# A change to a kernel

A Trainium2 kernel in raw Bass. Each change is traced through the code before it is run; then its result is given, and at the end why.

## The inputs

From the reference program:

~~~python
D_MODEL = 1024
BATCH = 1
SEQ = 1024
DEPTH = 1
DEC_BATCH = 8
DEC_SEQ = 4
PAST_LEN = 8192
PAGE_SIZE = 128
HEAD_DIM = 64
D_A = D_MODEL // 2
N_HEADS_A = D_A // HEAD_DIM
DILATED_PATTERNS = ((128, 1), (512, 4), (2048, 16))
MAX_WINDOW = max(w for w, _ in DILATED_PATTERNS)
BAND_BLOCK = 128
POOL_WINDOWS = (2, 4, 8, 16)
N_POOL_GROUPS = len(POOL_WINDOWS)
D_B = D_MODEL // 4
POOL_GROUP_DIM = D_B // N_POOL_GROUPS
POOL_BUF = max(POOL_WINDOWS) - 1
D_C = D_MODEL // 4
N_HEADS_C = D_C // HEAD_DIM
N_MEM = 256
D_MIX = D_A + D_B + D_C
D_IN = 3 * D_A + D_B + D_C
SPLITS = (D_A, 2 * D_A, 3 * D_A, 3 * D_A + D_B)
N_EXPERT_GROUPS = 4
EXPERTS_PER_GROUP = 8
TOP_K_INNER = 2
D_EXPERT = D_MODEL // 4
DN_ALPHA = (2.0 * DEPTH) ** 0.25
DN_BETA = (8.0 * DEPTH) ** -0.25
LN_EPS = 1e-5
ATTN_SCALE = HEAD_DIM ** -0.5
kernel_name = "hymba_dilated_pool_hmoe_step"
~~~

The reference program's inputs, by name, type and shape:

~~~text
x_prompt: float32 [1, 1024, 1024]
x_sample: float32 [8, 4, 1024]
cache_win_k: float32 [1, 8, 2048, 8, 64]
cache_win_v: float32 [1, 8, 2048, 8, 64]
state_pool: float32 [1, 8, 15, 256]
cache_mem_k: float32 [1, 8, 256, 4, 64]
cache_mem_v: float32 [1, 8, 256, 4, 64]
mem_prompt: float32 [1, 256, 1024]
w_in: float32 [1, 1024, 2048]
w_mem_kv: float32 [1, 1024, 512]
w_pool: float32 [1, 4, 64, 64]
pool_scale: float32 [1, 256]
w_o: float32 [1, 1024, 1024]
ln1_g: float32 [1, 1024]
ln1_b: float32 [1, 1024]
ln2_g: float32 [1, 1024]
ln2_b: float32 [1, 1024]
w_r1: float32 [1, 1024, 4]
b_r1: float32 [1, 4]
w_r2: float32 [1, 4, 1024, 8]
b_r2: float32 [1, 4, 8]
w_gate: float32 [1, 4, 8, 1024, 256]
w_up: float32 [1, 4, 8, 1024, 256]
w_down: float32 [1, 4, 8, 256, 1024]
~~~

## The kernel

This version passes the check below. Parts that the changes do not touch are left out, as marked.

~~~python
from contextlib import ExitStack
import concourse.bass as bass
import numpy as np
from concourse import mybir
F32 = mybir.dt.float32
F32R = mybir.dt.float32r
U32 = mybir.dt.uint32
ALU = mybir.AluOpType
ACT = mybir.ActivationFunctionType
AX = mybir.AxisListType
P = 128
D = 1024
# ... lines 13 to 17 left out
CH = SEQ // P + 1
# ... lines 19 to 33 left out
NEAR = list(range(WB - 512, WB))
# ... lines 35 to 84 left out
def build(nc, I, O):
    ctx = ExitStack()
    with ctx:
        def sem(name):
            return ctx.enter_context(nc.semaphore(name))
        def overlay(name, off, a, b):
            with ExitStack() as place:
                if off:
                    place.enter_context(nc.sbuf_tensor(name + "_before", [P, off], F32))
# ... lines 94 to 107 left out
        PS = ctx.enter_context(nc.psum_tensor("psum", [P, 8 * 512], F32))
        CS = ctx.enter_context(nc.sbuf_tensor("consts", [P, 4 * P + 34 + 2 * CH], F32))
        ST = ctx.enter_context(nc.sbuf_tensor("stats", [P, 420], F32))
        h1_d = nc.dram_tensor("h1_d", [TOK, D], F32, kind="Internal").ap()
        pair_d = nc.dram_tensor("pair_d", [NPAIR, D], F32, kind="Internal").ap()
        def at(off, *dims):
# ... lines 114 to 117 left out
            elif len(dims) == 3:
                v = v.rearrange("p (a b c) -> p a b c", a=dims[0], b=dims[1])
            elif len(dims) == 4:
                v = v.rearrange("p (a b c d) -> p a b c d", a=dims[0], b=dims[1], c=dims[2])
            return v
        def bank(n):
            return PS[:, 512 * n:512 * n + 512]
        ident, tri, ones, iota = (CS[:, P * n:P * n + P] for n in range(4))
        pool_inv = CS[:, 4 * P:4 * P + 34].rearrange("p (a b) -> p a b", a=2)
        tok1 = CS[:, 4 * P + 34:4 * P + 34 + CH]
        valid = CS[:, 4 * P + 34 + CH:4 * P + 34 + 2 * CH]
# ... lines 129 to 169 left out
        MN, DEN, RD = ST[:, 0:96], ST[:, 96:192], ST[:, 192:288]
# ... lines 171 to 196 left out
        s_S, s_min, s_exp = sem("s_S"), sem("s_min"), sem("s_exp")
        s_rd, s_norm = sem("s_rd"), sem("s_norm")
        s_T, s_Td, s_Ta, s_PV, s_OB = sem("s_T"), sem("s_Td"), sem("s_Ta"), sem("s_PV"), sem("s_OB")
# ... lines 200 to 205 left out
        s_ht, s_hte, s_rt = sem("s_ht"), sem("s_hte"), sem("s_rt")
        s_h1d = sem("s_h1d")
        s_M, s_rank, s_oh, s_ohx, s_idx = sem("s_M"), sem("s_rank"), sem("s_oh"), sem("s_ohx"), sem("s_idx")
        s_rx, s_ra = sem("s_rx"), sem("s_ra")
        s_pair, s_flag, s_gv, s_gs = (sem(n) for n in ("s_pair", "s_flag", "s_gv", "s_gs"))
        s_gf = [[sem(f"s_gf{i}_{h}") for h in range(2)] for i in range(4)]
        s_wd = [sem(f"s_wd{i}") for i in range(5)]
        s_gx = [sem(f"s_gx{i}") for i in range(5)]
        s_past = sem("s_past")
        s_wh, s_wl = sem("s_wh"), sem("s_wl")
        s_tp, s_xh, s_xl, s_gu, s_sil, s_av, s_tt, s_at, s_y, s_yd = (
            sem(n) for n in ("s_tp", "s_xh", "s_xl", "s_gu", "s_sil", "s_av", "s_tt", "s_at", "s_y", "s_yd"))
        s_ys = [sem(f"s_ys{i}") for i in range(2)]
        s_gb2 = sem("s_gb2")
        s_yp = [sem(f"s_yp{c}") for c in range(CH)]
        s_zero, s_ysum, s_vsum, s_root = (sem(n) for n in ("s_zero", "s_ysum", "s_vsum", "s_root"))
        s_f1, s_mean2, s_sq2, s_std2, s_fo = (sem(n) for n in ("s_f1", "s_mean2", "s_sq2", "s_std2", "s_fo"))
        s_out = sem("s_out")
        o_pos, o_eb, o_oh, o_ohx, o_idx = (sem(n) for n in ("o_pos", "o_eb", "o_oh", "o_ohx", "o_idx"))
        o_free = sem("o_free")
        o_w, o_g, o_s = sem("o_w"), sem("o_g"), sem("o_s")
# ... lines 227 to 234 stand in the diff
            j = PE_SUM.index(c)
            return PS[:, 1024 * (j % 4):1024 * (j % 4) + 1024]
        def summed(eng, c):
            if c in PE_SUM:
                eng.wait_ge(s_ysum, PE_SUM.index(c) + 1)
            else:
                eng.wait_ge(s_vsum, OWN_SUM.index(c) + 1)
        def overflow(eng):
            eng.wait_ge(s_flag, 1)
            return eng.If(eng.value_load(FLAG[0:1, 0:1], min_val=0, max_val=1) > 0)
        def rows(c):
            return P if c < CH - 1 else SMP
        W_G = {"q": 0, "k": 1, "v": 2, "u": 3, "m": 4}
        W_SLOT = [0, 1, 0, 1, 0]
        proj = []
        def parts(high, low, *ix):
            return tuple(t[(slice(None),) + ix] for t in (high, low))
        def proj_tile(dest3, grp, col):
            sl = W_SLOT[W_G[grp]]
            return [(d, lambda k, c=col, sl=sl: parts(WH[sl], WL[sl], k, slice(c, c + P)),
                     lambda k, a=a, n=n: parts(XH, XL, k, slice(a, a + n)), W_G[grp], s, P, n)
# ... lines 256 to 274 left out
        last_of = {g: max(n for n, t in enumerate(proj) if t[3] == g) for g in range(5)}
# ... lines 276 to 291 left out
        n_first = len(splits)
        for g in (1, 2, 3):
            sl = W_SLOT[g]
            splits += [(s_w[g], 16) + tuple(t[sl][:, k:k + 2, :] for t in (WF, WH, WL)) for k in range(0, KT, 2)]
        splits_of = {g: range(n_first + 4 * (g - 1), n_first + 4 * g) for g in (1, 2, 3)}
        def rounded_part(act, j):
            load, count, full, high, _ = splits[j]
            act.wait_ge(load, count)
            nc.scalar.copy(high, full).then_inc(s_hi, 1)
        def rest(dve, j):
            _, _, full, high, low = splits[j]
            dve.wait_ge(s_hi, j + 1)
            nc.vector.tensor_tensor(low, full, high.bitcast(F32), ALU.subtract).then_inc(s_lo, 1)
        def splits_after(n):
            for g in (2, 3):
                q = n // 2 - (last_of[g - 2] // 2 + 1)
                if 0 <= q < 4:
                    return [splits_of[g][q]]
            return []
        def wo_parts(k):
            return WO[:, k, :], WOH[:, k, :], WOL[:, k, :]
        def cat_parts(c):
# ... lines 314 to 320 stand in the diff
        items = []
        unit_items = []
        for u, (kind, hp, i) in enumerate(units):
            nb = i + 1 if kind == "w" else 2
            unit_items.append(list(range(len(items), len(items) + (nb + 1) // 2)))
            items += [(u, list(range(b0, min(b0 + 2, nb))), nb) for b0 in range(0, nb, 2)]
        NI = len(items)
        on_act = [units[u][0] == "w" or n % 2 == 1 for n, (u, _, _) in enumerate(items)]
        copied = [sum(on_act[m] == on_act[n] for m in range(n + 1)) for n in range(NI)]
        def item_done(eng, n):
            if on_act[n]:
                eng.wait_ge(s_Ta, copied[n])
            else:
                eng.wait_ge(s_Td, copied[n])
        extra = {u: [] for u in range(-1, NU)}
        extra[-1] = [("knew",)]
        sample_steps = ([("pool", j) for j in range(5)] + [("ss", s) for s in range(6)] + [("st", 0, 0), ("st", 0, 1)]
                        + [("ss", 6), ("ss", 7), ("pv", 0, 0), ("pv", 0, 1), ("st", 1, 0), ("st", 1, 1)]
                        + [("pv", 0, 2), ("pv", 0, 3), ("ot", 0)] + [("pv", 1, p) for p in range(4)] + [("ot", 1)])
        for j, e in enumerate(sample_steps):
            extra[32 - len(sample_steps) + j].append(e)
        extra[32].append(("ms",))
# ... lines 343 to 345 left out
        xlist = [e for u in range(-1, NU) for e in extra[u]]
        xnum = {e: n for n, e in enumerate(xlist)}
        xbank = {e: 6 + (u + 1) % 2 for u in range(-1, NU) for e in extra[u]}
        x_before = [sum(len(extra[w]) for w in range(-1, u)) for u in range(NU)]
        ring_user = [e for e in xlist if e[0] in ("ss", "pv", "ms", "mpv")]
        ring_no = {e: n for n, e in enumerate(ring_user)}
# ... lines 352 to 358 left out
        def score_at(u, s):
            return 1024 * (u // 2 % 2) + 512 * s + 256 * (u % 2) if units[u][0] == "c" else 1024 * s
        def to_score(u):
            return [u + 2] if u < W_UNITS - 2 else [v for v in (u + 2, u + 3) if v < NU and u % 2 == 0]
        def to_exp(u):
            return [u + 1] if u < W_UNITS - 1 else [u + 1, u + 2] if u == W_UNITS - 1 else [u + 2] if u + 2 < NU else []
        def load_table(sp, hp):
            if hp >= 2:
                sp.wait_ge(s_min, 2 * 8 * (hp - 1))
            elif hp == 0:
# ... lines 369 to 402 left out
        LX, RL, RS, DOWN = (ST[:, NE * n:NE * n + NE] for n in range(5, 9))
# ... lines 404 to 422 left out
        def _(sp):
            xv = I["xT"].rearrange("(k p) n -> p k n", p=P)
            wv = I["w_in"]
            for k in range(KT):
                sp.dma_start(XF[:, k, :], xv[:, k, :]).then_inc(s_xk[k], 16)
                sp.dma_start(WF[0][:, k, :], wv[0][:, k, :]).then_inc(s_xk[k], 16)
                if k == 1:
                    sp.dma_start(CS[:, :], I["c_small"]).then_inc(s_const, 16)
# ... lines 431 to 446 left out
            for n, e in enumerate(ring_user):
# ... lines 448 to 483 left out
            sp.wait_ge(s_OB, NU)
# ... lines 485 to 528 left out
            for e in range(4, NE):
                for half in range(2):
                    sp.wait_ge(s_gu, 2 * (e - 4) + half + 1)
                    load_gu(sp, e, half)
                if e >= 5:
                    sp.wait_ge(s_y, e - 4)
                    load_dn(sp, e)
            with overflow(sp):
                sp.wait_ge(s_y, NE)
                sp.wait_ge(o_eb, 1)
                with sp.Fori(0, BLOCKS) as b:
                    e = sp.value_load(EB[0:1, bass.ds(b, 1)], min_val=0, max_val=NE - 1)
                    sp.wait_ge(o_free, b + 1)
                    for w, d in (("w_gu", GUF), ("w_down", WD)):
                        sp.dma_start(d[0], I[w][bass.ds(e, 1)].rearrange("o p k n -> p (o k) n")).then_inc(o_w, 16)
                sp.wait_ge(o_s, 16 * BLOCKS)
            with sp.Else():
                sp.nop()
            sp.wait_ge(s_gu, 2 * NE)
            for v, n in (("ln2_g", 0), ("ln2_b", 1)):
                sp.dma_start(GB2[:, n, :], I[v].unsqueeze(0).broadcast_to([P, D])).then_inc(s_gb2, 16)
            sp.wait_ge(s_ys[0], 16 * (NE // 2))
# ... lines 551 to 560 stand in the diff
                sp.wait_ge(s_copy[i], 16 * DB * 2)
        @block.tensor
        def _(pe):
            def mm(out, lhsT, rhs, start, stop):
                return nc.tensor.matmul(out, lhsT, rhs, start=start, stop=stop, skip_group_check=True)
            def product(n, k):
                _, lt, rh, g, _, m, w = proj[n]
                out, l, r = bank(n % 8)[0:m, 0:w], lt(k), rh(k)
                if g == 4:
                    return mm(out, l, r, k == 0, k == KT - 1)
                mm(out, l[0], r[0], k == 0, False)
                mm(out, l[0], r[1], False, False)
                return mm(out, l[1], r[0], False, k == KT - 1)
            def busy(out, a, b, n):
                for _ in range(n):
                    mm(out, a, b, True, True)
            pe.wait_ge(s_dve, 1)
            busy(bank(7)[:, 0:P], at(51856, P), at(51856, P), 12)
            for k in range(KT):
                for n in range(8):
                    pe.wait_ge(s_lo, 2 + n % 3 if k == 0 else 2 * k + 4)
                    last = product(n, k)
# ... lines 583 to 597 left out
            def scores(u):
                kind, hp, i = units[u]
                if u and units[u - 1][0] == "w":
                    pe.wait_ge(s_min, 2 * u)
                if u >= W_UNITS + 4 and u % 2 == 0:
                    pe.wait_ge(s_exp, 2 * (u - 2))
                width = P * (i + 1) if kind == "w" else N_MEM
                for a in range(0, width, 512):
                    w = min(512, width - a)
                    for s in range(2):
                        h = slice(64 * s, 64 * s + 64)
                        q = (QT if kind == "w" else QC)[h, hp, i * P:i * P + P]
                        k = (KTT if kind == "w" else KM)[h, hp, a:a + w]
                        o = score_at(u, s) + a
                        last = mm(PS[:, o:o + w], q, k, True, True)
                        if a + w == width:
                            last.then_inc(s_S, 1)
            def transposes(n):
# ... lines 616 to 621 left out
                for j, kb in enumerate(blocks):
                    for s in range(2):
                        last = nc.tensor.transpose(b[:, (2 * j + s) * P:(2 * j + s) * P + P], SP[(u % 3) * 2 + s][:, kb * P:kb * P + P], ident)
                last.then_inc(s_T, 1)
            def values(n):
                u, blocks, nb = items[n]
                kind, hp, i = units[u]
# ... lines 629 to 634 left out
                for j, kb in enumerate(blocks):
                    for s in range(2):
                        c = (2 * hp + s) * HD
                        v = (V if kind == "w" else VM)[:, kb, c:c + HD]
                        last = mm(b[64 * s:64 * s + 64, 0:P], v, PTB[n % 4][:, 2 * j + s, :], kb == 0, kb == nb - 1)
                last.then_inc(s_PV, 1)
            def x_step(e, u):
# ... lines 642 to 647 left out
                if e[0] == "knew":
                    for m in range(4):
                        last = nc.tensor.transpose(bx[0:SMP, m * P:m * P + P], KTT[:, m, SEQ:TOK], ident)
                elif e[0] == "pool":
# ... lines 652 to 662 left out
                elif e[0] == "ss":
# ... lines 664 to 675 left out
                elif e[0] == "st":
                    _, g, hf = e
                    pe.wait_ge(s_srd, 1 + g)
                    for j in range(4):
                        t = 4 * hf + j
                        m = P if t < NVT else SMP
                        last = nc.tensor.transpose(bx[0:m, j * P:j * P + P], SS[:, g, t * P:t * P + m], ident)
                elif e[0] == "pv":
# ... lines 684 to 693 left out
                elif e[0] in ("ot", "mo"):
                    for hp in range(4):
                        last = nc.tensor.transpose(bx[:, hp * P:hp * P + P], OA[:, hp * P:hp * P + P], ident)
                elif e[0] == "ms":
# ... lines 698 to 703 left out
                elif e[0] == "mt":
                    pe.wait_ge(s_srd, 3)
                    for t in range(2):
                        last = nc.tensor.transpose(bx[:, t * P:t * P + P], PMS[:, t * P:t * P + P], ident)
# ... lines 708 to 720 left out
            for u in range(NU):
                for v in to_score(u):
# ... lines 723 to 730 left out
            pe.wait_ge(s_OB, NU)
            def mix(c, n, ks):
# ... lines 733 to 736 left out
                o = PS[0:m, 1024 * (c % 2) + 512 * n:1024 * (c % 2) + 512 * n + 512]
# ... lines 738 to 750 left out
            def h1_transposes(c):
                pe.wait_ge(s_h1, c + 1)
                m = rows(c)
                for hf in range(2):
                    if c >= 1:
                        pe.wait_ge(s_hte, 2 * (c - 1) + hf + 1)
                    for j in range(4):
                        k = 4 * hf + j
                        last = nc.tensor.transpose(bank(4 + hf)[:, j * P:j * P + m], H1[0:m, c, k * P:k * P + P], ident[0:m, 0:m])
                    last.then_inc(s_ht, 1)
            def router(c):
# ... lines 762 to 764 left out
                elif c < CH - 1:
# ... lines 766 to 770 left out
            def rank(c):
                pe.wait_ge(s_M, c + 1)
                m = rows(c)
                if 1 <= c < CH - 1:
                    pe.wait_ge(s_oh, 2 * c)
                o = ranks(c)
                mm(o, tri[0:m, 0:m], RM[c % 2][0:m, :], True, False)
                mm(o, ones[:, 0:m], RMP[c % 3], False, True).then_inc(s_rank, 1)
            def positions(c):
                m = rows(c)
                pe.wait_ge(s_oh, 2 * c + 1)
                mm(bank(2)[:, 0:NE], OH[2 * c][0:m, :], RVT[0][0:m, c, :], c == 0, c == CH - 1)
                pe.wait_ge(s_oh, 2 * c + 2)
                mm(bank(2)[:, 0:2 * NE].rearrange("p (a e) -> p a e", a=2), OH[2 * c + 1][0:m, :],
                   RVT[1][0:m, c, :].unsqueeze(1).broadcast_to([m, 2, NE]), False, c == CH - 1).then_inc(s_ohx, 1)
            def gates(c):
                m = rows(c)
                for k in range(2):
                    last = mm(bank(7)[:, 320:320 + NE], OH[2 * c + k][0:m, :], RVG[k][0:m, c, :],
                              c == 0 and k == 0, c == CH - 1 and k == 1)
                return last
            first, second = range(0, 2), range(2, KT)
            for c in range(CH):
                mix(c, 0, first)
                if c >= 2:
                    rank(c - 2)
                mix(c, 0, second)
                if c:
                    h1_transposes(c - 1)
                mix(c, 1, first)
                if c:
                    router(c - 1)
                mix(c, 1, second)
            rank(CH - 2)
            pe.wait_ge(s_r, CH - 1)
            for c in range(CH - 2):
                positions(c)
            pe.wait_ge(s_hte, 2 * (CH - 1))
            busy(bank(4), ident, CS[:, 0:4 * P], 4)
# ... lines 810 to 824 stand in the diff
                pe.wait_ge(s_gx[e % 5], 16 * (e // 5 + 1))
                if e:
                    pe.wait_ge(s_xl, 2 * e)
                for hf in range(2):
                    for j in range(4):
                        k = 4 * hf + j
                        last = nc.tensor.transpose(bank(hf)[:, j * P:j * P + CAP], XG[e % 5][0:CAP, k * P:k * P + P], ident[0:CAP, 0:CAP])
                    last.then_inc(s_tp, 1)
            def gate_up(e):
                pe.wait_ge(s_xl, 2 * e + 2)
                if e >= 2:
                    pe.wait_ge(s_av, e - 1)
                o = bank(2 + e % 2)[0:CAP, :]
                xh, xl, wh, wl = XGH[e % 2], XGL[e % 2], GUH[e % 2], GUL[e % 4]
                for k in range(KT):
                    if k % 2 == 0:
                        pe.wait_ge(s_wl, 4 * e + k // 2 + 1)
                    mm(o, xh[:, k, :], wh[:, k, :], k == 0, False)
                    mm(o, xh[:, k, :], wl[:, k, :], False, False)
                    last = mm(o, xl[:, k, :], wh[:, k, :], False, k == KT - 1)
                    if k % 4 == 3:
                        last.then_inc(s_gu, 1)
            def active_transposes(e):
# ... lines 848 to 850 left out
                for f in range(2):
                    last = nc.tensor.transpose(bank(6)[:, f * P:f * P + CAP], ACTV[e % 2][0:CAP, f * P:f * P + P], ident[0:CAP, 0:CAP])
# ... lines 853 to 871 left out
            with overflow(pe):
                pe.wait_ge(s_yd, 2 * NE)
                with pe.Fori(0, BLOCKS) as b:
# ... lines 875 to 877 left out
                    pe.wait_ge(o_g, b * 16 + 16)
                    for hf in range(2):
                        for j in range(4):
                            k = 4 * hf + j
                            last = nc.tensor.transpose(bank(hf)[:, j * P:j * P + P], XG[0][:, k * P:k * P + P], ident)
                        last.then_inc(o_tp, 1)
                    pe.wait_ge(o_w, b * 32 + 32)
                    pe.wait_ge(o_xgt, b * 2 + 2)
                    for n in range(4):
                        for k in range(KT):
                            last = mm(bank(2)[:, n * P:n * P + P], GUF[0][:, k, n * P:n * P + P], OXGT[:, k, :], k == 0, k == KT - 1)
                    last.then_inc(o_gu, 1)
                    pe.wait_ge(o_at, b + 1)
                    for n in range(2):
                        for f in range(2):
                            last = mm(bank(4 + n), AT[0][:, f, :], WD[0][:, f, 512 * n:512 * n + 512], f == 0, f == 1)
                    last.then_inc(o_y, 1)
            with pe.Else():
                pe.nop()
            pe.wait_ge(s_yd, 2 * NE)
            busy(bank(6), ident, CS[:, 0:4 * P], 20)
            for j, c in enumerate(PE_SUM):
# ... lines 900 to 906 stand in the diff
                    last = mm(o, ident[0:m, 0:m], YP[c][0:m, 1, 512 * n:512 * n + 512], False, True)
                last.then_inc(s_ysum, 1)
        @block.scalar
        def _(act):
            for j in range(splits_of[1][-1] + 1):
                rounded_part(act, j)
            for n in range(1, NPROJ, 2):
                act.wait_ge(s_proj, n + 1)
                proj_out(n, lambda to, src: nc.scalar.activation(to, src, ACT.Copy, scale=proj[n][4])).then_inc(s_pe_a, 1)
                for j in splits_after(n):
                    rounded_part(act, j)
            def evac(n):
                if on_act[n]:
                    act.wait_ge(s_T, n + 1)
                    transposed_out(act, nc.scalar.copy, n).then_inc(s_Ta, 1)
            def exps(u, s):
# ... lines 923 to 929 stand in the diff
                src = sp[:, 0:w] if kind == "w" else PS[:, score_at(u, s):score_at(u, s) + w]
                nc.scalar.activation(sp[:, 0:w], src, ACT.Exp, scale=-1.0, bias=MN[:, x:x + 1],
                                     accum_out=DEN[:, x:x + 1]).then_inc(s_exp, 1)
            def x_act(e):
                if e in (("ss", 3), ("ss", 7)):
                    g = e[1] // 4
                    act.wait_ge(s_smin, g + 1)
                    nc.scalar.activation(SS[:, g, 0:NK + SMP], SS[:, g, 0:NK + SMP], ACT.Exp, scale=-1.0,
                                         bias=SMN[:, g:g + 1], accum_out=SDEN[:, g:g + 1]).then_inc(s_sexp, 1)
                if e == ("ms",):
                    act.wait_ge(s_smin, 3)
                    nc.scalar.activation(PMS, bank(xbank[e])[:, 0:N_MEM], ACT.Exp, scale=-1.0,
                                         bias=SMN[:, 2:3], accum_out=SDEN[:, 2:3]).then_inc(s_sexp, 1)
            def o_out(u):
                kind, hp, i = units[u]
                act.wait_ge(s_PV, unit_items[u][-1] + 1)
                if (kind, hp, i) in (("w", 2, 0), ("c", 0, 0)):
                    act.wait_ge(s_xp, xnum[("pool", 4) if kind == "w" else ("pv", 1, 3)] + 1)
                nc.scalar.copy(CAT[:, hp + (0 if kind == "w" else 6), i * P:i * P + P], bank(6 + u % 2)[:, 0:P]).then_inc(s_OB, 1)
            def wo_rounded(k):
                act.wait_ge(s_wo[k // 4], 16)
                full, high, _ = wo_parts(k)
                nc.scalar.copy(high, full).then_inc(s_hi, 1)
            exps(0, 0)
            exps(0, 1)
            for u in range(NU):
                mine, kind = unit_items[u], units[u][0]
                small = len(mine) == 1
                if small and kind == "w":
                    for v in to_exp(u):
                        for s in range(2):
                            exps(v, s)
                for j, n in enumerate(mine):
                    evac(n)
                    if j == 0 and u:
                        o_out(u - 1)
                    for s in range(2):
                        if not small and j == min(2 * s, len(mine) - 1):
                            exps(u + 1, s)
                if u == W_UNITS - 1:
                    for s in range(2):
# ... lines 971 to 984 stand in the diff
                act.wait_ge(s_xe, len(xlist))
                full, high, _ = cat_parts(c)
                nc.scalar.copy(high, full).then_inc(s_hi, 1)
            cat_rounded(0)
            for k in range(WO_EARLY, KT):
                wo_rounded(k)
            for c in range(1, 4):
                cat_rounded(c)
            def h1t_copy(c):
                m = rows(c)
                for hf in range(2):
                    act.wait_ge(s_ht, 2 * c + hf + 1)
                    if c >= 1:
                        act.wait_ge(s_rt, c)
                    nc.scalar.copy(H1T[:, 4 * hf:4 * hf + 4, 0:m],
                                   bank(4 + hf).rearrange("p (j n) -> p j n", j=4)[:, :, 0:m]).then_inc(s_hte, 1)
            def exponents(c0, c1):
                c = slice(c0, c1)
                turn = 2 if c1 == CH else 0
                act.wait_ge(s_rx, turn + 1)
                nc.scalar.activation(L1[:, c, :], L1[:, c, :], ACT.Exp).then_inc(s_ra, 1)
# ... lines 1006 to 1046 left out
                    act.wait_ge(s_y, e - 1)
                nc.scalar.copy(AT[e % 2][:, :, 0:CAP], bank(6)[:, 0:2 * P].rearrange("p (a n) -> p a n", a=2)[:, :, 0:CAP]).then_inc(s_at, 1)
            weights_rounded(1)
            exponents(CH - 1, CH)
            tokens_rounded(0)
            for e in range(NE):
                if e:
                    active_out(e - 1)
                silu(e)
                if e + 1 < NE:
                    tokens_rounded(e + 1)
                if e + 2 < NE:
                    weights_rounded(e + 2)
            active_out(NE - 1)
            with overflow(act):
                with act.Fori(0, BLOCKS) as b:
                    for hf in range(2):
                        act.wait_ge(o_tp, b * 2 + (hf + 1))
                        nc.scalar.copy(OXGT[:, 4 * hf:4 * hf + 4, :], bank(hf).rearrange("p (j n) -> p j n", j=4)).then_inc(o_xgt, 1)
                    act.wait_ge(o_gu, b + 1)
                    nc.scalar.activation(OSIL.rearrange("p a n -> p (a n)"), bank(2)[:, 0:256], ACT.Silu).then_inc(o_sil, 1)
# ... lines 1068 to 1083 stand in the diff
            step = Steps(dve, s_dve)
            V_ = nc.vector
            step(V_.memset(at(51856, P), 0.0))
            step(V_.memset(EPSC, EPS))
            step(V_.memset(UP[:, :, 0:UH], 0.0))
            for j in range(splits_of[1][-1] + 1):
                rest(dve, j)
            for n in range(0, NPROJ, 2):
                dve.wait_ge(s_proj, n + 1)
                proj_out(n, lambda to, src: V_.tensor_scalar(to, src, proj[n][4], None, ALU.mult)).then_inc(s_pe_d, 1)
                for j in splits_after(n):
                    rest(dve, j)
            proj_done(dve, NPROJ - 1)
            def mins(u, s):
                kind, hp, i = units[u]
                x = 2 * u + s
                ps = PS[:, score_at(u, s):]
                if kind == "w":
                    dve.wait_ge(s_S, x + 1)
                    if i == 0:
                        dve.wait_ge(s_tb[hp % 2], 32 * (hp // 2 + 1))
                    if u >= 3 and s == 0:
                        dve.wait_ge(s_T, unit_items[u - 3][-1] + 1)
# ... lines 1107 to 1116 stand in the diff
                    transposed_out(dve, V_.tensor_copy, n).then_inc(s_Td, 1)
            def divided(u, s):
                kind, hp, i = units[u]
                w = P * (i + 1) if kind == "w" else N_MEM
                x = 2 * u + s
                if kind == "c" and s == 0:
                    return
                first = x if kind == "w" else x - 1
                dve.wait_ge(s_exp, x + 1)
                V_.reciprocal(RD[:, first:x + 1], DEN[:, first:x + 1]).then_inc(s_rd, x + 1 - first)
                dve.wait_ge(s_rd, x + 1)
# ... lines 1128 to 1140 stand in the diff
                step(V_.reciprocal(SRD[:, g:g + 1], SDEN[:, g:g + 1]))
                V_.tensor_scalar(p[:, 0:w], p[:, 0:w], SRD[:, g:g + 1], None, ALU.mult).then_inc(s_srd, 1)
            def x_out(e):
                x = xnum[e]
                dve.wait_ge(s_xp, x + 1)
                bx = bank(xbank[e])
                if e[0] == "knew":
                    V_.tensor_copy(KN[0:SMP, :], bx[0:SMP, :]).then_inc(s_xe, 1)
                elif e[0] == "pool":
                    if e[1] < 4:
                        t, hf = e[1] // 2, e[1] % 2
                        V_.tensor_scalar(CAT[:, 4 + t, 512 * hf:512 * hf + 512], bx, PSC[:, t:t + 1], None, ALU.mult).then_inc(s_xe, 1)
                    else:
                        step(V_.tensor_scalar(CAT[:, 4, SEQ:TOK], bx[:, 0:SMP], PSC[:, 0:1], None, ALU.mult))
                        V_.tensor_scalar(CAT[:, 5, SEQ:TOK], bx[:, SMP:2 * SMP], PSC[:, 1:2], None, ALU.mult).then_inc(s_xe, 1)
                elif e[0] == "ss":
                    g, kc = e[1] // 4, e[1] % 4
                    if e[1] == 0:
                        dve.wait_ge(s_bias, 16)
                        dve.wait_ge(s_pool, 3)
                        dve.wait_ge(s_store, 16 * (6 + 2 * DB))
                    if kc < 3:
                        V_.tensor_tensor(SS[:, g, kc * KC:kc * KC + KC], bx[:, 0:KC], SBIAS[:, kc * KC:kc * KC + KC], ALU.add).then_inc(s_xe, 1)
                    else:
# ... lines 1165 to 1167 left out
                        V_.tensor_reduce(SMN[:, g:g + 1], SS[:, g, 0:NK + SMP], AX.X, ALU.min).then_inc(s_smin, 1)
                        pending.append((g, NK + SMP, SS[:, g, :]))
                elif e[0] == "st":
# ... lines 1171 to 1176 left out
                elif e[0] == "pv":
# ... lines 1178 to 1181 left out
                elif e[0] == "ot":
# ... lines 1183 to 1189 left out
                elif e[0] == "ms":
                    V_.tensor_reduce(SMN[:, 2:3], bx[:, 0:N_MEM], AX.X, ALU.min).then_inc(s_smin, 1)
# ... lines 1192 to 1194 left out
                elif e[0] == "mt":
                    V_.tensor_copy(PTM.rearrange("p a b -> p (a b)"), bx[:, 0:2 * P]).then_inc(s_xe, 1)
                elif e[0] == "mpv":
                    V_.tensor_copy(OA, bx).then_inc(s_xe, 1)
                else:
                    for o in range(2):
                        for hp in range(2):
                            for s in range(2):
                                r = slice(64 * s, 64 * s + 64)
                                last = V_.tensor_copy(
                                    CAT[r, 6 + hp, SEQ:TOK].rearrange("p (j o t) -> p o j t", o=2, t=DT)[:, o],
                                    bx[r, (2 * o + hp) * P:(2 * o + hp) * P + P].rearrange("p (j o h t) -> p o h j t", j=4, o=2, t=DT)[:, o, 2 * hp + s])
                    last.then_inc(s_xe, 1)
            pending = []
            for e in extra[-1]:
                x_out(e)
            for u in range(2):
                for s in range(2):
                    mins(u, s)
            for s in range(2):
                divided(0, s)
            for u in range(NU):
                for e in pending:
                    normalise(*e)
# ... lines 1219 to 1230 stand in the diff
                    evac(n)
                    for v in to_score(u):
                        for s in range(2):
                            if j == min(2 * s, len(mine) - 1):
                                mins(v, s)
                    for s in range(2):
                        if u + 1 < NU and j == min(2 * s + 1, len(mine) - 1):
                            divided(u + 1, s)
                for e in extra[u]:
                    x_out(e)
            def cat_rest(c):
                full, high, low = cat_parts(c)
                dve.wait_ge(s_hi, len(splits) + (KT if c else WO_EARLY) + c + 1)
                V_.tensor_tensor(low, full, high.bitcast(F32), ALU.subtract).then_inc(s_lo, 1)
            cat_rest(0)
            for k in range(WO_EARLY, KT):
                full, high, low = wo_parts(k)
                dve.wait_ge(s_hi, len(splits) + 1 + k + 1)
                V_.tensor_tensor(low, full, high.bitcast(F32), ALU.subtract).then_inc(s_wor, 1)
            for c in range(1, 4):
                cat_rest(c)
            def first_norm(c):
# ... lines 1253 to 1257 left out
                V_.scalar_tensor_tensor(x, x, ALPHA, PS[0:m, 1024 * (c % 2):1024 * (c % 2) + 1024], ALU.mult, ALU.add).then_inc(s_r, 1)
# ... lines 1259 to 1271 left out
            def chosen(c):
# ... lines 1273 to 1281 left out
                step(V_.tensor_reduce(p, g4, AX.X, ALU.max))
# ... lines 1283 to 1285 left out
                step(V_.tensor_reduce(a, rl, AX.X, ALU.max))
                step(V_.scalar_tensor_tensor(rs, rl, a, down_, ALU.is_equal, ALU.mult))
                step(V_.tensor_reduce(p, rs, AX.X, ALU.max))
                step(V_.tensor_scalar(first, rs, p, None, ALU.is_equal))
                step(V_.scalar_tensor_tensor(rl, first, -2.0 * MASKED, rl, ALU.mult, ALU.add))
                step(V_.tensor_reduce(b, rl, AX.X, ALU.max))
                step(V_.scalar_tensor_tensor(rs, rl, b, down_, ALU.is_equal, ALU.mult))
                step(V_.tensor_reduce(p, rs, AX.X, ALU.max))
# ... lines 1294 to 1325 left out
            def gate_values(c0, c1):
# ... lines 1327 to 1330 left out
                step(V_.tensor_reduce(p_, L1[:, c, :], AX.X, ALU.add))
# ... lines 1332 to 1356 left out
            empty, pair = RS, RL
            step(V_.tensor_scalar(empty, bank(2)[:, 0:NE], 0.0, 1e6, ALU.is_equal, ALU.mult))
            V_.scalar_tensor_tensor(IDX[:, 0:NE], bank(2)[:, 0:NE], -1.0, empty, ALU.add, ALU.add).then_inc(s_idx, 1)
            def gates_out():
# ... lines 1361 to 1363 left out
                step(V_.tensor_reduce(NB[:, 0:1], CNT, AX.X, ALU.max))
# ... lines 1365 to 1385 left out
            step(V_.tensor_scalar(pair, bank(2)[:, NE:2 * NE], 0.0, float(TOK), ALU.is_gt, ALU.mult))
            step(V_.scalar_tensor_tensor(pair, bank(2)[:, 0:NE], -1.0, pair, ALU.add, ALU.add))
            V_.tensor_tensor(IDX[:, NE:2 * NE], pair, empty, ALU.add).then_inc(s_pair, 1)
# ... lines 1389 to 1401 left out
            with overflow(dve):
# ... lines 1403 to 1419 left out
                ostep(V_.tensor_reduce(RX[:, 0, 0:BLOCKS] if BLOCKS <= NE else RX.rearrange("p c e -> p (c e)")[:, 0:BLOCKS], OTMP, AX.X, ALU.add))
# ... lines 1421 to 1424 left out
                for k in range(2):
                    ostep(V_.tensor_tensor(RX, RE[k], OPRE[0].unsqueeze(1).broadcast_to([P, CH, NE]), ALU.mult))
                    ostep(V_.tensor_reduce(m1, RX, AX.X, ALU.add))
# ... lines 1428 to 1442 left out
                        if n >= 4:
                            dve.wait_ge(o_ohx, b * 2 * CH + (n - 3))
                        V_.tensor_scalar(OOH[n % 4], iota, OPOS[:, n % 2, n // 2:n // 2 + 1], None, ALU.is_equal).then_inc(o_oh, 1)
                    dve.wait_ge(o_ohx, b * 2 * CH + 2 * CH)
                    bstep(V_.tensor_copy(OLF, bank(1)[:, 0:4]), 2)
                    bstep(V_.tensor_scalar(OPRE[0][:, 0:2], OLF[:, 0:2], 0.0, 1e6, ALU.is_equal, ALU.mult), 3)
                    bstep(V_.scalar_tensor_tensor(OPRE[0][:, 0:2], OLF[:, 0:2], -1.0, OPRE[0][:, 0:2], ALU.add, ALU.add), 4)
                    bstep(V_.tensor_copy(OLI, OPRE[0][:, 0:2]), 5)
                    dve.sem_inc(o_idx, 1)
                    dve.wait_ge(o_sil, b + 1)
                    V_.tensor_tensor(AT[0].rearrange("p a n -> p (a n)"), OSIL.rearrange("p a n -> p (a n)"),
                                     bank(2)[:, 256:512], ALU.mult).then_inc(o_at, 1)
                    dve.wait_ge(o_y, b + 1)
                    for n in range(2):
                        h = slice(512 * n, 512 * n + 512)
                        V_.scalar_tensor_tensor(YS[0][:, h], bank(4 + n), OLF[:, 2:3], XG[0][:, h], ALU.mult, ALU.add).then_inc(o_yd, 1)
            with dve.Else():
                dve.nop()
            dve.wait_ge(s_gb2, 32)
            step(V_.tensor_scalar(GB2[:, 0, :], GB2[:, 0, :], ALPHA / 2, None, ALU.mult))
            def own_sum(c):
# ... lines 1464 to 1474 stand in the diff
            G = nc.gpsimd
            wv = I["w_in"]
            proj_done(pool, last_of[0])
            G.dma_start(WF[0], wv[2]).then_inc(s_w[2], 16)
            proj_done(pool, last_of[1])
            G.dma_start(WF[1], wv[3]).then_inc(s_w[3], 16)
            proj_done(pool, last_of[2])
            G.dma_start(WF[0], I["w_mem_kv"]).then_inc(s_w[4], 16)
            G.dma_start(MT, I["memT"]).then_inc(s_mem, 16)
            proj_done(pool, n_x - 1)
            pool.wait_ge(s_state, 48)
            pool.wait_ge(s_dve, 3)
            pool.wait_ge(s_const, 16)
            def sums(u, a, b, n, ap):
                step(G.tensor_tensor(ap(a, 0, 1, n), ap(u, 0, 1, n), ap(u, 0, 0, n - 1), ALU.add))
                step(G.tensor_tensor(ap(b, 0, 3, n), ap(a, 0, 3, n), ap(a, 0, 1, n - 2), ALU.add))
                step(G.tensor_tensor(ap(a, 1, 7, n), ap(b, 1, 7, n), ap(b, 1, 3, n - 4), ALU.add))
                step(G.tensor_tensor(ap(b, 1, 15, n), ap(a, 1, 15, n), ap(a, 1, 7, n - 8), ALU.add))
            def prompt_ap(x, t0, lo, hi):
                return x[:, t0:2, lo:hi]
            def sample_ap(x, t0, lo, hi):
# ... lines 1496 to 1612 left out
def kernel(**inputs):
# ... lines 1614 to 1617 left out
    ins = {n: nc.dram_tensor(n, a.shape, F32, kind="ExternalInput").ap() for n, a in arrays.items()}
    outs = {n: nc.dram_tensor("out_" + n, s, F32, kind="ExternalOutput").ap() for n, s in _OUT.items()}
# ... lines 1620 to 1622 left out
~~~

## The check

Each version is built for the chip and then run in the instruction-level simulator with its race detector on. The run must end, and the outputs must be finite and agree with the reference within bounds. A version can fail by a data race, a semaphore race, a deadlock, NaN or inf, wrong values, a read of memory that it has not written, or a refusal by the build. The simulator fills memory that was never written with NaN and refuses most reads of bytes that still belong to an earlier tile.

## Change 1, to the kernel above

~~~diff
--- before.py
+++ after.py
@@ -227,8 +227,10 @@
         o_tp, o_xgt, o_gu, o_sil, o_at, o_y, o_yd = (sem(n) for n in
                                                            ("o_tp", "o_xgt", "o_gu", "o_sil", "o_at", "o_y", "o_yd"))
         block = ctx.enter_context(nc.Block())
-        OWN_SUM = (0, 1, 2, 5, 8)
-        PE_SUM = [c for c in range(CH) if c not in OWN_SUM]
+        LAST = [CH - 1] + list(range(CH - 1))
+        OWN_SUM = (8, 0, 1, 2, 5)
+        PE_SUM = [c for c in LAST if c not in OWN_SUM]
+        turn_of = {c: j for j, c in enumerate(LAST)}
         def row_sum(c):
             if c in OWN_SUM:
                 return YP[c][:, 0, :]
@@ -314,7 +316,7 @@
             m = rows(c)
             blocks = (t[:, D * c:D * c + KT * m].rearrange("p (k n) -> p k n", k=KT) for t in (CATH, CATL))
             return (CAT[:, :, c * P:c * P + m],) + tuple(blocks)
-        WO_SPLIT_AT = {40: 0, 42: 1, 44: 2, 46: 3}
+        WO_SPLIT_AT = {39: 0, 41: 1, 43: 2, 45: 3}
         WO_EARLY = len(WO_SPLIT_AT)
         units = [("w", hp, i) for hp in range(4) for i in (0, 7, 1, 6, 2, 5, 3, 4)] + [("c", hp, i) for hp in range(2) for i in range(8)]
         NU, W_UNITS = len(units), 32
@@ -551,10 +553,10 @@
             sp.wait_ge(s_ys[1], 16 * (NE // 2))
             pr = pair_d.rearrange("(k n) d -> n k d", k=2)
             sp.wait_ge(s_y, NE)
-            for c in range(CH):
+            for c in LAST:
                 sp.dma_start(YP[c][0:rows(c), :, :], pr[c * P:c * P + rows(c), :, :]).then_inc(s_yp[c], 16)
-            for c in range(CH):
-                sp.wait_ge(s_fo, c + 1)
+            for c in LAST:
+                sp.wait_ge(s_fo, turn_of[c] + 1)
                 sp.dma_start(O["y"][c * P:c * P + rows(c), :], RF[c][0:rows(c), :]).then_inc(s_out, 16)
             sp.wait_ge(s_out, 16 * CH)
             for i in range(2):
@@ -810,15 +812,15 @@
             h1_transposes(CH - 1)
             router(CH - 1)
             positions(CH - 2)
+            busy(bank(4), ident, CS[:, 0:4 * P], 6)
+            rank(CH - 1)
+            positions(CH - 1)
             pe.wait_ge(s_gv, 1)
             for c in range(CH - 1):
                 gates(c)
-            rank(CH - 1)
-            positions(CH - 1)
             counts = bank(7)[:, CH * NE:CH * NE + NE]
             mm(counts, ones, RMP[(CH - 1) % 3], False, False)
             mm(counts, ones[0:SMP, :], RM[(CH - 1) % 2][0:SMP, :], False, True)
-            busy(bank(4), ident, CS[:, 0:4 * P], 3)
             pe.wait_ge(s_gv, 2)
             gates(CH - 1).then_inc(s_gs, 1)
             def gather_transposes(e):
@@ -900,7 +902,7 @@
                 m = rows(c)
                 pe.wait_ge(s_yp[c], 16)
                 if j >= 4:
-                    pe.wait_ge(s_f1, PE_SUM[j - 4] + 1)
+                    pe.wait_ge(s_f1, turn_of[PE_SUM[j - 4]] + 1)
                 for n in range(2):
                     o = row_sum(c)[0:m, 512 * n:512 * n + 512]
                     mm(o, ident[0:m, 0:m], YP[c][0:m, 0, 512 * n:512 * n + 512], True, False)
@@ -923,7 +925,7 @@
                 kind, hp, i = units[u]
                 w = P * (i + 1) if kind == "w" else N_MEM
                 x = 2 * u + s
-                act.wait_ge(s_min, x + 1 if kind == "w" else 4 * (u // 2) + 4)
+                act.wait_ge(s_min, x + 1 if kind == "w" else 2 * u + 2)
                 sp = SP[(u % 3) * 2 + s]
                 if kind == "c":
                     act.wait_ge(s_T, unit_items[u - 3][-1] + 1)
@@ -971,14 +973,14 @@
                         exps(u + 2, s)
                 for e in extra[u]:
                     x_act(e)
+                if kind == "c":
+                    for v in to_exp(u):
+                        for s in range(2):
+                            exps(v, s)
                 if u in WO_SPLIT_AT:
                     act.wait_ge(s_S, 2 * 32)
                     act.wait_ge(s_store, 16 * (6 + 2 * DB))
                     wo_rounded(WO_SPLIT_AT[u])
-                if kind == "c":
-                    for v in to_exp(u):
-                        for s in range(2):
-                            exps(v, s)
             o_out(NU - 1)
             def cat_rounded(c):
                 act.wait_ge(s_OB, NU)
@@ -1068,16 +1070,16 @@
             with act.Else():
                 act.nop()
             nc.scalar.activation(MV2[:, 3, 3:4], EPSC, ACT.Sqrt).then_inc(s_root, 1)
-            for c in range(CH):
+            for t, c in enumerate(LAST):
                 m = rows(c)
                 r, mu, sq, std = row_sum(c)[0:m, :], MV2[0:m, c, 0:1], MV2[0:m, c, 1:2], MV2[0:m, c, 2:3]
                 summed(act, c)
-                if c:
-                    act.wait_ge(s_sq2, c)
+                if t:
+                    act.wait_ge(s_sq2, t)
                 nc.scalar.activation(SPARE[0:m, :], r, ACT.Identity, scale=-1.0 / D, accum_out=mu).then_inc(s_mean2, 1)
-                act.wait_ge(s_mean2, c + 1)
+                act.wait_ge(s_mean2, t + 1)
                 nc.scalar.activation(SPARE[0:m, :], r, ACT.Square, bias=mu, accum_out=sq).then_inc(s_sq2, 1)
-                act.wait_ge(s_sq2, c + 1)
+                act.wait_ge(s_sq2, t + 1)
                 nc.scalar.activation(std, sq, ACT.Sqrt, scale=ALPHA ** 2 / 4 / D, bias=EPSC[0:m, :]).then_inc(s_std2, 1)
         @block.vector
         def _(dve):
@@ -1107,10 +1109,10 @@
                     w = P * (i + 1)
                     V_.tensor_tensor_reduce(SP[(u % 3) * 2 + s][:, 0:w], ps[:, 0:w], TB[hp % 2][s][:, SEQ - w:SEQ],
                                             1.0, 3e38, ALU.add, ALU.min, MN[:, x:x + 1]).then_inc(s_min, 1)
-                elif u % 2 == 0 and s == 0:
-                    dve.wait_ge(s_S, x + 4)
-                    four = PS[:, score_at(u, 0):score_at(u, 0) + 1024].rearrange("p (s a n) -> p s a n", s=2, a=2)
-                    V_.tensor_reduce(MN[:, x:x + 4].rearrange("p (a s) -> p s a", s=2), four, AX.X, ALU.min).then_inc(s_min, 4)
+                elif s == 0:
+                    dve.wait_ge(s_S, 4 * (u // 2) + 4)
+                    pair = PS[:, score_at(u - u % 2, 0):score_at(u - u % 2, 0) + 1024].rearrange("p (s a n) -> p s a n", s=2, a=2)
+                    V_.tensor_reduce(MN[:, x:x + 2], pair[:, :, u % 2, :], AX.X, ALU.min).then_inc(s_min, 2)
             def evac(n):
                 if not on_act[n]:
                     dve.wait_ge(s_T, n + 1)
@@ -1128,13 +1130,15 @@
                 for y in range(first, x + 1):
                     p = SP[(u % 3) * 2 + y % 2][:, 0:w]
                     V_.tensor_scalar(p, p, RD[:, y:y + 1], None, ALU.mult).then_inc(s_norm, 1)
-            def normalised(c):
+            def normalised(c, between=None):
                 m = rows(c)
                 r, out, mu, std = row_sum(c)[0:m, :], RF[c][0:m, :], MV2[0:m, c, 0:1], MV2[0:m, c, 2:3]
-                dve.wait_ge(s_std2, c + 1)
+                dve.wait_ge(s_std2, turn_of[c] + 1)
                 step(V_.reciprocal(std, std))
                 V_.scalar_tensor_tensor(out, r, mu, GB2[0:m, 0, :], ALU.add, ALU.mult).then_inc(s_f1, 1)
-                dve.wait_ge(s_f1, c + 1)
+                if between is not None:
+                    own_sum(between)
+                dve.wait_ge(s_f1, turn_of[c] + 1)
                 V_.scalar_tensor_tensor(out, out, std, GB2[0:m, 1, :], ALU.mult, ALU.add).then_inc(s_fo, 1)
             def normalise(g, w, p):
                 dve.wait_ge(s_sexp, g + 1)
@@ -1219,12 +1223,14 @@
                 pending.clear()
                 mine = unit_items[u]
                 if u >= W_UNITS:
-                    for v in to_score(u):
-                        for s in range(2):
-                            mins(v, s)
+                    ahead = to_score(u)
+                    if ahead:
+                        mins(ahead[0], 0)
                     for s in range(2):
                         if u + 1 < NU:
                             divided(u + 1, s)
+                    if ahead:
+                        mins(ahead[1], 0)
                     evac(mine[0])
                     mine = []
                 for j, n in enumerate(mine):
@@ -1464,11 +1470,10 @@
                 dve.wait_ge(s_yp[c], 16)
                 y = YP[c][0:rows(c)]
                 V_.tensor_tensor(y[:, 0, :], y[:, 0, :], y[:, 1, :], ALU.add).then_inc(s_vsum, 1)
+            own_sum(8)
             own_sum(0)
-            for c in range(CH):
-                if c + 1 in OWN_SUM:
-                    own_sum(c + 1)
-                normalised(c)
+            for c in LAST:
+                normalised(c, {8: 1, 0: 2, 3: 5}.get(c))
         @block.gpsimd
         def _(pool):
             step = Steps(pool, s_pl)
~~~

### Trace

1. The hunks, in order.
   - `LAST`, `OWN_SUM`, `PE_SUM`, `turn_of`: final norm order becomes 8, 0..7.
   - `WO_SPLIT_AT`: 39, 41, 43, 45.
   - SP tail: `YP` loads and `y` stores in `LAST` order, waits on `s_fo`.
   - PE: `rank(8)` and `positions(8)` move before `s_gv` and `gates`; the bank 4 `busy` moves up, 3 to 6.
   - PE sums: `s_f1` index through `turn_of`.
   - ACT `exps`: wait on `s_min` is now `2u+2` for kind "c".
   - ACT unit loop: "c" exps go before the WO rounding.
   - ACT final norm: counts by `t`.
   - DVE `mins`: one unit per reduce, `s_min` +2.
   - DVE `normalised`: optional `own_sum` between its two passes.
   - DVE "c" loop: one min before `divided`, one after.
   - DVE tail: new order.

2. Final order. CH = 1024/128+1 = 9, so `LAST` = 8,0,1,...,7. `PE_SUM` = [3,4,6,7], the same list as before. Banks are 0-1, 2-3, 4-5, 6-7, and `j >= 4` is never true, so the `s_f1` wait is not emitted.

3. Does `s_vsum` follow `OWN_SUM`? DVE issues `own_sum(8)`, `own_sum(0)`, then 1 inside `normalised(8)`, 2 inside `normalised(0)`, 5 inside `normalised(3)`. That is 8,0,1,2,5, matching `(8, 0, 1, 2, 5)`. ACT at chunk 5 waits for `s_vsum` 5, which is emitted three turns before DVE needs `s_std2` 7. No cycle. `own_sum` is defined later in the same function, but the first call comes after the definition.

4. Norm semaphores. For chunk 8, t=0: Identity raises `s_mean2` to 1, Square raises `s_sq2` to 1, Sqrt raises `s_std2` to 1; DVE waits `turn_of[8]+1` = 1. For chunk 3, t=4: ACT waits `s_sq2` 4 before reusing `SPARE`, and DVE waits `s_std2` 5. For chunk 7, t=8: all counts are 9. SP waits `s_fo` in the same order. `own_sum(1)` writes only `YP[1]` between the passes of chunk 8; `dve.wait_ge(s_f1, turn_of[c] + 1)` still separates the second pass from the first. The placement of `RF` is left out; no printed line shows a dependence on chunk order.

5. Router move: can `rank(8)` damage an accumulation in bank 7? `gates(0)` opens with start=True and clears the bits of its bank. Formerly `rank(8)`, also start=True, ran inside the gates group; now it precedes it, which only removes an interleaving. `ranks(c)` is left out, but `positions(8)` waits `s_oh` 18, so DVE has produced both masks from the rank before any gate is written. `counts` still follows `gates(0)`, whose start cleared bank 7, so its start=False overwrites on first touch.

6. Could this deadlock? `positions(8)` needs DVE's masks of chunk 8. The previous order also needed them before `gates(8)` and `s_gs`, so DVE cannot need the final gates first. The only thing now delayed is `gates(0..7)`, whose result is marked by that same `s_gs`. As for `busy(bank(4))`, `h1_transposes(8)` fills bank 4 and ACT copies it; the wait in `router` is left out, yet `positions(8)` depends on chunk 8's logits only later than `busy`. An unread bank 4 would need `router(8)` to run before its `H1T` operand exists; the printed lines do not show this, and nothing points to it.

7. `WO_SPLIT_AT`: `s_hi` is still raised in order k=0..3 before `cat_rounded(0)`, so `len(splits) + WO_EARLY + 1` still counts rightly. At u=39 ACT keeps the waits on `s_S` 64 and `s_store`. The load behind `s_wo[0]` is in left-out lines. The shift is one unit, and `exps(41)` is now issued ahead of the rounding.

8. `mins` by unit. At u=30 `to_score` gives [32,33]; with s=0 both run, with s=1 neither does. Unit 32: waits `s_S` 68, reads banks 0 and 1, columns 0:256 of each, writes `MN[64:66]`, `s_min` 66. Unit 33: waits 68, reads columns 256:512, writes `MN[66:68]`, `s_min` 68. The view `pair[:, :, u % 2, :]` is [128,2,256], reduced to [128,2]: s order matches x, x+1. At u=44 the list is [46,47], ending at `s_min` 96. At u=46 and odd u it is empty, guarded by `if ahead`.

9. Readers of `s_min`: `exps(32)` waits 66, `exps(33)` 68, `exps(47)` 96. PE waits `2u` only behind window units, up to 64. PE overwrites banks 0 and 1 in `scores(36)` after `s_exp` 68; `exps(33)` itself waited for `s_min` 68, so both reduces are finished. No read-against-write hazard.

10. Cycle over the new DVE order? At even u=40: `mins(42)` waits `s_S` 88, needing `scores(42)` after `s_exp` 80, that is exps of units below 40. `divided(41)` waits `s_exp` 84, at x=83; `exps(41)` was issued by ACT at u=39 and needs `s_min` 84, given by `mins(41)` at DVE u=38. Then `mins(43)` gives 88, used by `exps(43)` at ACT u=41. No wait points forward.

11. Same bank, two engines: `exps(32,0)` may read bank 0 from `s_min` 66 on, while DVE reduces unit 33 out of banks 0 and 1. The old wait of 68 kept them apart. Nothing orders them now. The Trainium skill's PSUM page says two engines reading one bank and quadrant together collide on silicon, reads included. The bytes are disjoint columns and neither access writes, so as a memory race there is no conflicting pair. Against PE's writes the bank remains guarded: both reduces wait `4 * (u // 2) + 4`. Whether the simulator reports read against read is not shown by any printed line, so this remains an open risk.

12. Weighing. Counts, orders and shapes all close. The riskiest new access is the unit 33 reduce beside `exps(32)`; its values are protected by `dve.wait_ge(s_S, 4 * (u // 2) + 4)` and PE's `s_exp` wait, and only a read-read bank check would refuse it. The forecast is a narrow pass, with a bank conflict as the main alternative.

Verdict before the run: it passes the check (chance of passing: 60 in 100).

### Result

The version failed with a data race.

~~~text
PsumBankConflict: PSUM bank conflict (core 0): Activation READ(psum) and the earlier DVE READ(psum) both use PSUM bank 0, partitions 0-31, and nothing orders them: the earlier instruction is DVE instruction #390 and engine Activation is only synchronized with DVE instructions through #386.
Prior Instruction I-8308 : DVE TensorReduce out=[dt.float32@stats_set+74:[[420, 128], [1, 2]]] in=[dt.float32@psum_set+256:[[4096, 128], [512, 2], [1, 256]]] op=AluOpType.min axis=AxisListType.X  update:S[s_min]+=2
Current Instruction I-6680 : ACT Activation wait:S[s_T]>=82 out=[dt.float32@back_set+8448:[[24960, 128], [1, 256]], dt.float32@stats_set+168:[[420, 128], [1, 1]]] in=[dt.float32@psum_set:[[4096, 128], [1, 256]], dt.float32@stats_set+72:[[420, 128], [1, 1]], -1, 0] func=ActivationFunctionType.Exp  update:S[s_exp]++1
~~~

## Trying a fix

Step 11 found it: `exps(32, 0)`, I-6680, reads PSUM bank 0 after DVE #386, while unit 33's reduce I-8308, DVE #390, reads columns 256:512. Every "c" exp must wait for its pair's second `s_min` increment; restoring that one wait keeps the split reduces.

~~~diff
--- before.py
+++ after.py
@@ -926,5 +926,5 @@
                 w = P * (i + 1) if kind == "w" else N_MEM
                 x = 2 * u + s
-                act.wait_ge(s_min, x + 1 if kind == "w" else 2 * u + 2)
+                act.wait_ge(s_min, x + 1 if kind == "w" else 4 * (u // 2) + 4)
                 sp = SP[(u % 3) * 2 + s]
                 if kind == "c":
~~~

`exps(32)` and `exps(33)` now wait for 68, after both reduces; later reuse of the banks is held by PE's `s_exp` wait. The new risk is a cycle, but `divided(41)` needs `exps(41)`, whose count of 84 is reached at DVE unit 38, before `mins(43)` gives 88. Chunk 8's earlier turn and bank 4's `busy` could hide a second fault, since `RF` and `router` rest on left-out lines. A pass is likely. Chance of passing: 82 in 100.

The patched version passed the check.

The run confirms that the restored wait ends the reported conflict; no chip run was made. The message is misread: "`exps(32, 0)`, I-6680" is `exps(36, 0)`, since `stats+72` is x = 72, and "unit 33's reduce" with `stats+74` is unit 37's. The cure gives up the Exp of an even unit running beside the divide and the second reduce that DVE issues after that unit's own reduce; for `exps(36, 0)` these are `divided(35, 1)` and `mins(37, 0)`.

## Why change 1 failed

The order of events is at `u` = 34 on DVE. `mins(36, 0)` brings `s_min` to 74, which was all that `2 * u + 2` asked of `exps(36, 0)`. DVE then issues the three compute instructions of `divided(35, 1)`, and after them the reduce of `mins(37, 0)`, which brings `s_min` to 76. No wait put that reduce before or after the Exp.

The rule comes from the message and from the Trainium skill's PSUM page: two engines may not use one bank and quadrant at once, reads and disjoint columns included. Before the change, one reduce covered both units and added 4, and the Exp waited for `4 * (u // 2) + 4` = 76, so DVE had finished with the bank.

By that page, a real overlap on a chip raises `PSUM_COLLISION` and mostly gives colliding reads wrong data; no chip run is shown.

The trace in hindsight. Step 11 found the mechanism, at units 32 and 33, with "Nothing orders them now", and cited the page that counts reads against reads. For that pair the quoted sentence is false. At `u` = 30 DVE issues `mins(33, 0)` before `divided(31, s)`, and at `u` = 31 ACT waits in `evac` for PE's transposes of unit 31, which read what that divide wrote, before it issues `exps(32, 0)`. PE's own wait for the divide is in left-out lines; the first kernel passed, so its transposes are taken to follow the divide. It then set this aside as "no conflicting pair" and "an open risk", and step 12 forecast a pass. The assumption that the check might ignore two reads was unsupported: the check's text names data races without exempting two reads, and the first run shows that it reports a PSUM bank conflict between two reads as one. Step 12's statement that the values are protected holds only against PE's writes, since by that page colliding reads mostly return wrong data.

Tracing a middle pair would have made it firm. At `u` = 34, `to_score` gives [36, 37] and `to_exp` gives [36], while `divided` stands between the calls `mins(ahead[0], 0)` and `mins(ahead[1], 0)`. The patched version passed with that order kept and only the wait restored.

Step 3 also miscounts: `own_sum(5)` is issued at chunk 3, turn 4, and chunk 5 is turn 6, so it is two turns ahead, not three.

To carry over. When a wait on a PSUM reduce is loosened, list every access the other engine still has to make to that bank and quadrant, reads and disjoint columns included. Each of them must be ordered before or after this engine's own access; one that comes earlier in the other engine's program must be covered by the wait or by another one, if only through a third engine, and one that comes later must itself be behind a wait.
